# A change to a kernel

A Trainium2 kernel in raw Bass. Each change is traced through the code before it is run; then its result is given, and at the end why.

## The inputs

From the reference program:

~~~python
D_MODEL = 1024
BATCH = 1
SEQ = 512
DEPTH = 2
MLA_HEADS = 8
MLA_NOPE_DIM = 128
MLA_ROPE_DIM = 64
MLA_V_DIM = 128
MLA_Q_RANK = 384
MLA_KV_RANK = 256
ROPE_THETA = 10000.0
SWA_Q_HEADS = 16
SWA_KV_HEADS = 4
SWA_HEAD_DIM = 64
WINDOW = 128
REL_BUCKETS = 32
REL_MAX_DIST = 128
D_FF = 4 * D_MODEL
BLOCK = 128
LN_EPS = 1e-5
RMS_EPS = 1e-6
DEPTH_2 = 1
CONV_W = D_MODEL // 2
N_HEADS = 8
HEAD_DIM = (D_MODEL - CONV_W) // N_HEADS
ATTN_W = N_HEADS * HEAD_DIM
IN_COLS = 3 * CONV_W + 3 * ATTN_W
CONV_K = 3
D_FF_2 = 2816
PLE_DIM = 256
DILATED_PAIRS = ((128, 1), (512, 4), (2048, 16))
EPS = 1e-6
_drawn_inputs = setup_inputs
def setup_inputs(seed=0):
    out = dict(first_inputs(seed))
    for name, value in second_inputs(seed + 1).items():
        if name != "x":
            out[name + "_2"] = value
    return out
def setup_inputs(seed=0):
    import zlib
    import numpy as np
    out = dict(_drawn_inputs(seed))
    spreads = {}
    factors = {'mla_g_q': 8.0,
     'mla_g_kv': 8.0,
     'swa_sinks': 8.0,
     'rel_bias': 3.158,
     'conv_b_2': 8.0,
     'q_norm_g_2': 4.221,
     'k_norm_g_2': 4.064,
     'ffn_conv_b_2': 8.0,
     'g_ple_2': 21.594}
    for name, (base, spread) in spreads.items():
        noise = np.random.default_rng([zlib.crc32(name.encode()), seed]).standard_normal(out[name].shape)
        drawn = base * np.exp(spread * noise) if base else spread * noise
        out[name] = __import__('jax').numpy.asarray(drawn.astype(out[name].dtype))
    for name, factor in factors.items():
        out[name] = (out[name] * factor).astype(out[name].dtype)
    return out
~~~

## The kernel

This version passes the check below. Parts that the changes do not touch are left out, as marked.

~~~python
from contextlib import ExitStack
import numpy as np
import concourse.bass as bass
from concourse import mybir
ALU = mybir.AluOpType
ACT = mybir.ActivationFunctionType
F32 = mybir.dt.float32
F32R = mybir.dt.float32r
P = 128
T = 512
D = 1024
KT = D // P
BANK = 512
SLAB = 2048
# ... lines 15 to 18 left out
HEAD_SCALE = 64.0 ** -0.5
# ... lines 20 to 34 left out
MIX_ATT = 103
PLE_PROJ = 105
FFN_A, FFN_A_DOWN = 106, 118
# ... lines 38 to 40 left out
FF_A, FF_B = 12, 10
# ... lines 42 to 44 left out
SUM_READY = {"mla_q": 1, "mla_kv": 2, "ln": 2, "conv": 19, "ffn": 20, "ple": 21}
# ... lines 46 to 48 left out
X_IN, MLA_O, LN_0, LN_1, SWA_O, LN_2, LN_3, MIX_Y, FFN_X, PLE_X = 0, 8, 16, 32, 48, 56, 72, 88, 96, 104
# ... lines 50 to 55 left out
def place(g):
    if g in THIRDS:
        return 2
    return (g + sum(g > n for n in THIRDS)) % 2
# ... lines 60 to 87 left out
        self.tiles = [list(range(first[i], i + 1)) for i in range(4)]
# ... lines 89 to 106 left out
CAUSAL, BAND = Heads(False), Heads(True)
def program(nc, slabs, x_t, ple_t, vecs, rel_bias, onehot, line_mask, rope, mats, causal, dilated, out):
    ctx = ExitStack()
    with ctx:
# ... lines 111 to 115 left out
        w_hi = [keep(f"w_hi{s}", [P, SLAB], F32R) for s in range(2)]
        w_lo = [keep(f"w_lo{s}", [P, SLAB], F32R) for s in range(2)]
# ... lines 118 to 123 left out
        tmp = keep("tmp", [P, 2, 2, T])
# ... lines 125 to 141 left out
        ps = ctx.enter_context(nc.psum_tensor("ps", [P, 8, BANK], F32))
        floors = [0]
        def part(floor, *specs):
            made = []
            with ExitStack() as shared:
                if floor:
                    floors[0] += 1
                    shared.enter_context(nc.sbuf_tensor(f"floor{floors[0]}", [P, floor], F32))
# ... lines 150 to 184 left out
        p_raw, p_hi, p_lo, mix_part, _ = part(
# ... lines 186 to 190 left out
        h_hi, h_lo, top = part(0, ("h_hi", [P, FF_A, T], F32R), ("h_lo", [P, FF_A, T], F32R))
        gate, gconv, silu, ffh, top = part(
            top, ("gate", [P, 2, T + 2], F32), ("gconv", [P, 2, T], F32), ("silu", [P, 2, T], F32),
            ("ffh", [P, 2, T], F32))
# ... lines 195 to 202 left out
        cast_hi, cast_lo = sem("cast_hi"), sem("cast_lo")
        slab_done = sem("slab_done")
        slab_read = sem("slab_read")
        act_ready = sem("act_ready")
        x_landed = [sem(f"x_landed{i}") for i in range(len(PIECES))]
        x_hi = sem("x_hi")
        const_landed, p_landed = sem("const_landed"), sem("p_landed")
        eps_set, warm_set = sem("eps_set"), sem("warm_set")
        act_link, dve_link = sem("act_link"), sem("dve_link")
        sq_done = sem("sq_done")
        sum_ready, mean_done = sem("sum_ready"), sem("mean_done")
# ... lines 214 to 225 left out
        v_zeroed, u_zeroed = sem("v_zeroed"), sem("u_zeroed")
# ... lines 227 to 230 left out
        ff_step, h_ready = sem("ff_step"), sem("h_ready")
        proj_done, proj_read = sem("proj_done"), sem("proj_read")
        part_done, part_read = sem("part_done"), sem("part_read")
        last_done, last_read = sem("last_done"), sem("last_read")
        p_split, sig_done, out_ready, stored = (sem("p_split"), sem("sig_done"),
                                                          sem("out_ready"), sem("stored"))
        class Attention:
            def __init__(self, name, heads, score_banks, trans_bank, ahead):
                self.h, self.score_banks, self.trans_bank, self.ahead = heads, score_banks, trans_bank, ahead
                self.scored = sem(name + "_scored")
                self.biased = sem(name + "_biased")
# ... lines 242 to 255 left out
        dil = Attention("dil", CAUSAL, [0, 0], 3, 1)
# ... lines 257 to 263 left out
        def head_values(g, e):
            b = banks(g)
            return ps[:, b:b + 2, :].rearrange("p t (x e c) -> p (t x) e c", e=2, c=64)[:, :, e, :]
        assert all(slab_width(g) == SLAB for g in range(SWA_KV, FFN_A_DOWN))
        def banks(g):
            flip = MLA_OUT <= g < MLP0 or g >= MIX_OUT
            return 2 * ((g + flip) % 2)
# ... lines 271 to 278 left out
        def last_bank(n):
            return (banks(PLE_GATE + 3), banks(PLE_GATE + 3) + 1, 4)[n]
        def att_bank(t):
            return (0, 1, 2, 7, 3, 4, 5, 6)[t]
        def out_banks(g):
            return 4 if g - 2 in AFTER_NORM else banks(g)
        block = ctx.enter_context(nc.Block())
        @block.sync
        def _(sp):
# ... lines 288 to 294 left out
                sp.dma_start(dst, src).then_inc(const_landed, 16)
            with sp.Fori(1, SLABS // 2) as n:
                for s in range(2):
                    sp.wait_ge(cast_lo, n * 2 + (s - 1))
                    sp.dma_start(stage[s][:, :], slabs[bass.ds(n * 2 + s, 1)].rearrange("a p w -> p (a w)"))\
                      .then_inc(landed[s], 16)
        @block.gpsimd
        def _(pool):
            nc.gpsimd.memset(tmp[:, 0, 0, 0:3 * P], 0.0).then_inc(warm_set, 1)
            nc.gpsimd.memset(eps[:, 0:1], LN_EPS).then_inc(eps_set, 1)
            nc.gpsimd.memset(eps[:, 1:2], RMS_EPS).then_inc(eps_set, 1)
            pool.wait_ge(slab_done, SWA_KV + 1)
            for v in (sv_hi, sv_lo):
# ... lines 308 to 316 stand in the diff
        @block.scalar
        def _(act):
            links = [0]
            def link(ins):
                links[0] += 1
                ins.then_inc(act_link, 1)
                act.wait_ge(act_link, links[0])
            def cast(g, more=0, width=None):
                if g >= SLABS:
                    return
                s, p, w = g % 2, place(g), width or slab_width(g)
                act.wait_ge(landed[s], 16 * (g // 2 + s) + more * 8)
                if g >= 2:
                    act.wait_ge(slab_done, place_free(g) + more)
                nc.scalar.activation(w_hi[p][:, 0:w], stage[s][:, 0:w], ACT.Copy).then_inc(cast_hi, 1)
# ... lines 332 to 335 left out
            def rstd_copy(name, dst, bank):
                act.wait_ge(spread_done, NORM[name])
                nc.scalar.activation(dst[:, :], ps[:, bank, :], ACT.Copy).then_inc(rstd_ready, 1)
            def load_table(func):
                link(nc.scalar.activation(table_mark[:, :], eps[:, 0:1], func))
            def exps(a, prob, u, sink=None):
                h = a.h
                for k, i in enumerate(h.order):
                    n = 4 * (u % 16) + i
                    act.wait_ge(a.biased, 4 * u + k + 1)
# ... lines 346 to 352 left out
            def turn_hi(a, pt_hi, u):
                for n, w in enumerate(a.h.segments):
# ... lines 355 to 357 left out
                    nc.scalar.activation(pt_hi[:, BANK * n:BANK * n + w], ps[:, a.trans_bank + n, 0:w],
                                         ACT.Copy).then_inc(a.turn_hi, 1)
# ... lines 360 to 362 left out
            load_table(ACT.Copy)
            for p, (a, b) in enumerate(PIECES):
                c = slice(2 * P * a, 2 * P * b)
                act.wait_ge(first_landed[p], 16)
                nc.scalar.activation(w_hi[0][:, c], stage[0][:, c], ACT.Copy)\
                    .then_inc(first_hi if p < len(PIECES) - 1 else cast_hi, 1)
                act.wait_ge(x_landed[p], 16)
                nc.scalar.activation(act_hi[:, a:b, :], y[:, a:b, :], ACT.Copy).then_inc(x_hi, 1)
# ... lines 371 to 377 left out
            for j in range(3):
                g = MLA_IN + j
                b = banks(g)
                act.wait_ge(slab_done, g + 1)
                if j < 2:
                    nc.scalar.activation(c_raw[:, 2 * j:2 * j + 2, :], ps[:, b:b + 2, :], ACT.Copy)
                    nc.scalar.activation(tmp[:, j, :, :], ps[:, b:b + 2, :], ACT.Square).then_inc(c_read, 1)
                else:
                    act.wait_ge(c_split, 1)
                    nc.scalar.activation(rope_raw[:, :], ps[:, b + 1, :], ACT.Copy).then_inc(rope_in, 1)
                    nc.scalar.activation(c_raw[:, 4, :], ps[:, b, :], ACT.Copy)
                    nc.scalar.activation(tmp[:, 0, 0, :], ps[:, b, :], ACT.Square).then_inc(c_read, 1)
                cast(g + 2)
            root("mla", 8)
            for t in range(5):
                act.wait_ge(c_full, t + 1)
                nc.scalar.activation(c_hi[:, t, :], c_raw[:, t, :], ACT.Copy).then_inc(c_split, 1)
            act.wait_ge(rope_out, 1)
            nc.scalar.activation(kr_hi[:, :], rope_cos[:, :], ACT.Copy).then_inc(rope_hi, 1)
            for half in range(2):
                g = MLA_HALF + 4 * half
                for p in range(2):
# ... lines 400 to 409 left out
                    nc.scalar.activation(qr_hi[:, p, :], rope_cos[:, :], ACT.Copy).then_inc(rope_hi, 1)
                for p, dst in ((2, kn_hi), (3, mv_hi)):
                    b = 4 * (p - 2)
                    act.wait_ge(slab_done, g + p + 1)
                    for q in range(2):
                        nc.scalar.activation(dst[:, 2 * q:2 * q + 2, :], ps[:, b + 2 * q:b + 2 * q + 2, :],
                                             ACT.Copy).then_inc(proj_hi, 1)
# ... lines 417 to 419 left out
                def mla_out(u):
                    act.wait_ge(mla.mixed, u + 1)
                    nc.scalar.activation(act_hi[:, u, :], ps[:, 6 + u % 2, :], ACT.Copy).then_inc(mla.out_hi, 1)
# ... lines 423 to 437 left out
            def layer_norm(first, n, gain, beta, last=False):
# ... lines 439 to 441 left out
                nc.scalar.activation(tmp[:, 0, :, :], y[:, 0:2, :], ACT.Square).then_inc(sq_done, 1)
# ... lines 443 to 447 left out
                def squares(h, j):
# ... lines 449 to 520 left out
            nc.scalar.activation(halves(swa_k_hi[:, :, :]), by_halves(banks(g)), ACT.Copy).then_inc(proj_hi, 1)
# ... lines 522 to 538 left out
            def swa_out(t):
                act.wait_ge(swa.out_read, t + 1)
                nc.scalar.activation(o_hi[:, t, :], (stat, rstd)[t % 2][:, :], ACT.Copy).then_inc(swa.out_hi, 1)
# ... lines 542 to 544 left out
            for p in range(8):
                if p == 1:
                    act.wait_ge(swa.biased, 16)
                    load_bias(8, 4, strips_landed)
                elif p == 3:
                    act.wait_ge(swa.biased, 32)
# ... lines 551 to 562 left out
                elif p == 7:
                    act.wait_ge(swa.biased, 64)
# ... lines 565 to 570 left out
                nc.scalar.activation((sum1, sum2)[p % 2][:, :], ps[:, 4, :], ACT.Copy).then_inc(den_copied, 1)
# ... lines 572 to 576 left out
            for p in range(4):
                act.wait_ge(act_ready, LN_3 + 8 + 2 * p + 2)
                if p >= 2:
                    act.wait_ge(mix_sq, p - 1)
                nc.scalar.activation(tmp[:, p % 2, :, :], y[:, 2 * p:2 * p + 2, :], ACT.Square).then_inc(sq_done, 1)
# ... lines 582 to 587 left out
            def conv_squares(i):
                act.wait_ge(conv_done, i + 1)
                nc.scalar.activation(tmp[:, 1, :, :], yc[:, 2 * i:2 * i + 2, :], ACT.Square).then_inc(sq_done, 1)
            conv_squares(0)
            def conv_hi(t):
                act.wait_ge(conv_done, 2 + t + 1)
                nc.scalar.activation(o_hi[:, t, :], yc[:, t, :], ACT.Copy).then_inc(mix_hi, 1)
            def qk_hi(half, p):
                g = (DIL_A, DIL_B)[half]
                dst, raw, scale = ((dq_hi, tmp[:, 0, :, :], HEAD_SCALE), (dk_hi, k_raw, 1.0))[p]
                act.wait_ge(slab_read, g + p + 1)
                nc.scalar.activation(tmp[:, 1, :, :], raw, ACT.Square).then_inc(qk_sq, 1)
# ... lines 600 to 602 left out
                elif half:
                    conv_hi(2)
                if half and p:
                    root("k1", 16)
# ... lines 607 to 613 left out
                nc.scalar.activation(dst[:, :, :], raw, ACT.Copy, scale=scale).then_inc(proj_hi, 1)
            def v_hi(half):
                g = (DIL_A, DIL_B)[half]
                act.wait_ge(slab_read, g + 3)
                nc.scalar.activation(dv_hi[:, :, :], tmp[:, 0, :, :], ACT.Copy).then_inc(proj_hi, 1)
            def dil_out(u):
                r, t = 64 * (u % 2), u // 2
                act.wait_ge(dil.mixed, u + 1)
                nc.scalar.activation(o_hi[r:r + 64, 4 + t, :], ps[r:r + 64, 6, :], ACT.Copy,
                                     scale=vec[r:r + 64, VEC["g_oa"] + t:VEC["g_oa"] + t + 1])\
                    .then_inc(dil.out_hi, 1)
# ... lines 625 to 627 left out
            def dil_head(u):
                if u % 4 < 3:
                    exps(dil, d_prob, u + 1)
# ... lines 631 to 637 left out
            exps(dil, d_prob, 0)
            for u in range(4):
# ... lines 640 to 642 left out
                elif u == 2:
                    cast(DIL_B)
                turn_hi(dil, d_pt_hi, u)
# ... lines 646 to 648 left out
            load_table(ACT.Sqrt)
            conv_squares(1)
            root("conv")
            qk_hi(1, 0)
            qk_hi(1, 1)
            load_table(ACT.Exp)
            conv_hi(3)
            v_hi(1)
            exps(dil, d_prob, 4)
            cast(MIX_OUT + 1)
            for u in range(4, 8):
                dil_head(u)
                turn_hi(dil, d_pt_hi, u)
# ... lines 662 to 677 stand in the diff
            def proj_part(n):
                t, m = PROJ_PARTS[n]
                b = att_bank(t)
                if n < 4:
                    act.wait_ge(proj_done, n + 1)
                else:
                    act.wait_ge(slab_done, PLE_PROJ + 1)
                nc.scalar.activation(proj[:, t:t + m, :], ps[:, b:b + m, :], ACT.Copy)\
# ... lines 686 to 693 stand in the diff
            for n in range(3):
                proj_part(n)
            rms_out(slab_read, MIX_ATT + 2, [6, 7], 3, "g_ffn")
            for n in range(3, 5):
                proj_part(n)
            cast(FFN_A + 1)
            cast(FFN_A + 2)
            root("ffn")
            load_table(ACT.Silu)
            rstd_copy("ffn", rstd, 7)
            for rnd, (first, down, before, count) in enumerate(((FFN_A, FFN_A_DOWN, 0, FF_A),
                                                                (FFN_B, FFN_B_DOWN, FF_A, FF_B))):
                def gated(b, more, tile):
                    act.wait_ge(conv_done, 6 + before + b + 1 + more)
                    nc.scalar.activation(silu[:, b, :], gconv[:, b, :], ACT.Silu).then_inc(silu_done, 1)
                    act.wait_ge(ffh_done, before + b + 1 + more)
                    nc.scalar.activation(h_hi[:, tile, :], ffh[:, b:b + 1, :], ACT.Copy).then_inc(ffh_hi, 1)
# ... lines 711 to 715 left out
                with act.Fori(1 if rnd == 0 else 0, count // 2) as i:
# ... lines 717 to 719 left out
                if rnd == 0:
                    for j in range(8):
                        cast(down + j + 2)
# ... lines 723 to 749 left out
        def _(dve):
# ... lines 751 to 755 left out
            def split(dst, src, hi):
                return nc.vector.tensor_tensor(dst, src, f32(hi), ALU.subtract)
            def split_scaled(dst, src, scale, hi, op=ALU.mult):
                return nc.vector.scalar_tensor_tensor(dst, src, scale, f32(hi), op, ALU.subtract)
            def cast(g, more=0, width=None):
                if g >= SLABS:
                    return
                s, p, w = g % 2, place(g), width or slab_width(g)
                dve.wait_ge(cast_hi, g + 1 + more)
                split(w_lo[p][:, 0:w], stage[s][:, 0:w], w_hi[p][:, 0:w]).then_inc(cast_lo, 1)
# ... lines 766 to 769 left out
            def invert_root(name, width=4, at=0):
                v, s, r, q = (x[:, at:at + width] for x in (tok_v, tok_s, tok_r, tok_q))
                dve.wait_ge(std_ready, NORM[name])
                if name in ("mix", "attn", "ffn", "ple"):
# ... lines 774 to 781 left out
            def bias(a, prob, u, table, floor=None):
# ... lines 783 to 786 left out
                for m, group in enumerate(h.groups):
                    dve.wait_ge(a.scored, scored_before(a, u, m) + 1)
                    for i in group:
                        bank, c = h.place[i]
                        w, n = h.width[i], 4 * (u % 16) + i
                        nc.vector.tensor_tensor_reduce(
                            prob[:, u % 2, h.off[i]:h.off[i] + w], ps[:, at + bank, c:c + w], table(w),
                            -1.0, HUGE if floor is None else floor, ALU.add, ALU.min,
                            negmax[:, n:n + 1]).then_inc(a.biased, 1)
# ... lines 796 to 818 left out
            def sums(tiles, squares, squared, first, last, with_mean):
                for dst, parts, wait in ((sum1, [y[:, t, :] for t in tiles], False), (sum2, squares, True)):
                    if dst is sum1 and not with_mean:
                        continue
                    if wait:
                        dve.wait_ge(sq_done, squared)
                    if first and len(parts) == 2:
                        ins = nc.vector.tensor_tensor(dst[:, :], parts[0], parts[1], ALU.add)
                        parts = []
                    elif first:
                        ins = nc.vector.tensor_copy(dst[:, :], parts[0])
                        parts = []
                    for k, part in enumerate(parts):
                        ins = nc.vector.tensor_tensor(dst[:, :], dst[:, :], part, ALU.add)
                        if k < len(parts) - 1:
                            link(ins)
                    if last:
                        ins.then_inc(sum_ready, 1)
                    else:
                        link(ins)
# ... lines 839 to 848 left out
            def layer_norm(first, n, scaled=False, last=False):
# ... lines 850 to 857 left out
                def add_half(h, j):
# ... lines 859 to 863 left out
                    add(2 * j, c, half_banks(banks(g), h), scaled).then_inc(slab_read if h else half_read, 1)
                def half_sums(h, j):
# ... lines 866 to 872 left out
                    if j == 3:
                        ins.then_inc(sum_ready, 1)
# ... lines 875 to 879 left out
                    if j == 3:
                        ins.then_inc(sum_ready, 1)
# ... lines 882 to 905 left out
                def lo(h, p):
                    c = half_cols(h)
                    dve.wait_ge(norm_hi, 8 * n + 4 * h + p + 1)
                    if last:
                        for t in (2 * p, 2 * p + 1):
                            split_scaled(act_lo[:, t, c], y[:, t, c], col("g_mix", t), act_hi[:, t, c])\
                                .then_inc(act_ready, 1)
                    else:
                        pair_ = slice(2 * p, 2 * p + 2)
                        split(act_lo[:, pair_, c], y[:, pair_, c], act_hi[:, pair_, c]).then_inc(act_ready, 2)
# ... lines 916 to 970 left out
            for p, (a, b) in enumerate(PIECES):
# ... lines 972 to 977 left out
                split(w_lo[0][:, c], stage[0][:, c], w_hi[0][:, c]).then_inc(cast_lo if last else first_lo, 1)
                dve.wait_ge(x_hi, p + 1)
                split(act_lo[:, a:b, :], y[:, a:b, :], act_hi[:, a:b, :]).then_inc(act_ready, b - a)
# ... lines 981 to 1004 left out
            nc.vector.tensor_tensor(sum1[:, :], sum1[:, :], tmp[:, 1, 0, :], ALU.add).then_inc(sum_ready, 1)
            nc.vector.tensor_copy(sum2[:, :], tmp[:, 1, 1, :]).then_inc(slab_read, 1)
# ... lines 1007 to 1009 left out
            nc.vector.tensor_tensor(sum2[:, :], sum2[:, :], tmp[:, 0, 0, :], ALU.add).then_inc(sum_ready, 1)
            nc.vector.tensor_copy(negmax[:, 0:1], tmp[:, 0, 0, 0:1]).then_inc(slab_read, 1)
# ... lines 1012 to 1018 left out
            for t in range(5):
                bank, gain = (4, col("g_q", t)) if t < 3 else (5, col("g_kv", t - 3))
                nc.vector.scalar_tensor_tensor(c_raw[:, t, :], c_raw[:, t, :], gain, ps[:, bank, :],
                                               ALU.mult, ALU.mult).then_inc(c_full, 1)
                if t:
                    dve.wait_ge(c_split, 1 + t)
                    split(c_lo[:, t - 1, :], c_raw[:, t - 1, :], c_hi[:, t - 1, :]).then_inc(c_ready, 1)
            dve.wait_ge(c_split, 6)
            split(c_lo[:, 4, :], c_raw[:, 4, :], c_hi[:, 4, :]).then_inc(c_ready, 1)
# ... lines 1028 to 1030 left out
            split(kr_lo[:, :], rope_cos[:, :], kr_hi[:, :]).then_inc(rope_lo, 1)
            for half in range(2):
                g = MLA_HALF + 4 * half
                for p in range(2):
# ... lines 1035 to 1041 left out
                    split(qr_lo[:, p, :], rope_cos[:, :], qr_hi[:, p, :]).then_inc(rope_lo, 1)
# ... lines 1043 to 1054 left out
                def mla_out(u):
                    dve.wait_ge(mla.out_hi, u + 1)
                    split(act_lo[:, u, :], ps[:, 6 + u % 2, :], act_hi[:, u, :]).then_inc(act_ready, 1)
# ... lines 1058 to 1072 left out
            split(halves(swa_k_lo[:, :, :]), by_halves(banks(g)), halves(swa_k_hi[:, :, :])).then_inc(slab_read, 1)
# ... lines 1074 to 1098 left out
            def swa_out(t):
                dve.wait_ge(swa.out_hi, t + 1)
                split(o_lo[:, t, :], (stat, rstd)[t % 2][:, :], o_hi[:, t, :]).then_inc(act_ready, 1)
# ... lines 1102 to 1175 left out
            def conv_out(t):
# ... lines 1177 to 1179 left out
                split(o_lo[:, t, :], yc[:, t, :], o_hi[:, t, :]).then_inc(act_ready, 1)
            def conv_tile(j):
# ... lines 1182 to 1192 left out
                else:
                    ins.then_inc(part_read, 1)
                    dve.wait_ge(part_read, j // 2 + 1)
# ... lines 1196 to 1201 left out
            def qk_full_out(half, p):
                raw, gain = ((tmp[:, 0, :, :], "qn_g"), (k_raw, "kn_g"))[p]
# ... lines 1204 to 1207 left out
            def qk_lo(half, p):
                hi, lo, raw, scale = ((dq_hi, dq_lo, tmp[:, 0, :, :], HEAD_SCALE), (dk_hi, dk_lo, k_raw, 1.0))[p]
                dve.wait_ge(proj_hi, DIL_HI + 3 * half + p + 1)
                split_scaled(lo[:, :, :], raw, scale, hi[:, :, :]).then_inc(dil_ready, 1)
            def v_out(half):
# ... lines 1213 to 1220 left out
                split(dv_lo[:, :, :], tmp[:, 0, :, :], dv_hi[:, :, :]).then_inc(dil_ready, 1)
# ... lines 1222 to 1224 left out
            def dil_out(u):
                r, t = 64 * (u % 2), u // 2
                dve.wait_ge(sq_done, SQUARED["dil"] + (u >= 4) + u + 1)
                split_scaled(o_lo[r:r + 64, 4 + t, :], ps[r:r + 64, 6, :],
                             vec[r:r + 64, VEC["g_oa"] + t:VEC["g_oa"] + t + 1],
                             o_hi[r:r + 64, 4 + t, :]).then_inc(dil.out_read, 1)
                if u % 2:
# ... lines 1232 to 1238 left out
                    dve.wait_ge(dil.out_read, u + 1)
                    nc.vector.tensor_copy(mark[:, :], sum2[:, 0:1]).then_inc(act_ready, 1)
            def mix_tile(j):
# ... lines 1242 to 1245 left out
                nc.vector.tensor_tensor(y[:, j, :], y[:, j, :], ps[:, 7, :], ALU.add)\
                    .then_inc(slab_read if j % 4 == 3 else part_read, 1)
# ... lines 1248 to 1266 left out
            divide(dil, d_prob, 0)
            conv_tile(1)
            for u in range(4):
# ... lines 1270 to 1273 left out
                elif u == 2:
                    conv_taps(1, 1)
                elif u == 3:
                    link(nc.vector.tensor_tensor(yc[:, 2, :], yc[:, 2, :], conv[:, 0, :], ALU.mult))
                if u < 3:
                    divide(dil, d_prob, u + 1)
                if u:
                    dil_out(u - 1)
                turn_lo(dil, d_pt_hi, d_pt_lo, u)
# ... lines 1283 to 1285 left out
                elif u == 2:
# ... lines 1287 to 1290 left out
            dve.wait_ge(sq_done, SQUARED["dil"] + 5)
            link(nc.vector.tensor_tensor(sum1[:, :], sum1[:, :], tmp[:, 1, 0, :], ALU.add))
            nc.vector.tensor_tensor(sum1[:, :], sum1[:, :], tmp[:, 1, 1, :], ALU.add).then_inc(sum_ready, 1)
# ... lines 1294 to 1306 left out
            dve.wait_ge(dil.turned, 3 * 4)
            qk_out(1, 1)
            conv_out(2)
            mean_squares("k1", 6, 1.0, 16)
            invert_root("k1", 16)
# ... lines 1312 to 1320 left out
            divide(dil, d_prob, 4)
            mix_tile(1)
            cast(MIX_OUT + 1)
            for u in range(4, 8):
                if u < 7:
                    dil_bias(u + 1)
                    mix_tile(2 * (u - 3))
                    divide(dil, d_prob, u + 1)
                if u > 4:
                    dil_out(u - 1)
                turn_lo(dil, d_pt_hi, d_pt_lo, u)
                if u < 7:
                    mix_tile(2 * (u - 3) + 1)
                if u == 5:
                    cast(MIX_ATT)
                elif u == 6:
                    cast(MIX_ATT + 1)
            dil_out(7)
            def rms_out(tiles, n, gain, squared):
                for k, t in enumerate(tiles):
                    dve.wait_ge(mix_hi, n_hi[0] + 1)
                    n_hi[0] += 1
# ... lines 1343 to 1359 stand in the diff
                else:
                    b = att_bank(2 * j)
# ... lines 1362 to 1372 stand in the diff
            cast(FFN_A + 2)
            dve.wait_ge(rstd_ready, RSTD["ffn"])
            dve.wait_ge(u_zeroed, 2)
            for rnd, (first, down, before, count) in enumerate(((FFN_A, FFN_A_DOWN, 0, FF_A),
                                                                (FFN_B, FFN_B_DOWN, FF_A, FF_B))):
                def gated(b, more, tile, tap):
                    at = before + b
                    bank = banks(first + b)
                    dve.wait_ge(slab_done, first + b + 1 + more)
                    nc.vector.tensor_tensor(gate[:, b, 2:T + 2], ps[:, bank, :], rstd[:, :], ALU.mult)\
                        .then_inc(ff_step, 1)
                    nc.vector.tensor_tensor(ffh[:, b, :], ps[:, bank + 1, :], rstd[:, :], ALU.mult)\
                        .then_inc(slab_read, 1)
# ... lines 1386 to 1398 left out
                    split(h_lo[:, tile, :], ffh[:, b:b + 1, :], h_hi[:, tile, :]).then_inc(h_ready, 1)
# ... lines 1400 to 1404 left out
                with dve.Fori(1 if rnd == 0 else 0, count // 2) as i:
                    for b in range(2):
                        gated(b, i * 2, bass.ds(i * 2 + b, 1),
                              lambda name, k: vec[:, bass.ds(i * 2 + (VEC[name] + k * 22 + before + b), 1)])
                        cast(first + b + 2, i * 2, SLAB)
                for j in range(8):
                    g = down + j
                    dve.wait_ge(slab_done, g + 1)
                    nc.vector.tensor_tensor(y[:, j, :], y[:, j, :], ps[:, banks(g), :], ALU.add)\
# ... lines 1414 to 1420 left out
            for j in range(3):
                b = banks(PLE_GATE + j)
# ... lines 1423 to 1441 left out
        def _(pe):
            def product(out, l_hi, l_lo, r_hi, r_lo, start, stop, shared=False):
                mm = nc.tensor.matmul
                mm(out, l_lo, r_hi, start=start, stop=False, skip_group_check=shared)
                mm(out, l_hi, r_hi, start=False, stop=False, skip_group_check=shared)
                return mm(out, l_hi, r_lo, start=False, stop=stop, skip_group_check=shared)
            def gemm(g, outs, kt, hi, lo, ready=None, more=0, free=None, at=0):
                s = place(g)
# ... lines 1450 to 1453 left out
                if g:
                    pe.wait_ge(cast_lo, g + 1 + more)
# ... lines 1456 to 1463 left out
            def plain(g, kt=KT, hi=act_hi, lo=act_lo, ready=None, more=0, n=2, free=None):
                b = out_banks(g)
                gemm(g, [ps[:, b + m, :] for m in range(n)], kt, hi, lo, ready, more, free)
            def act_tiles(gen):
                return lambda k: pe.wait_ge(act_ready, gen + k + 1)
            def half_gemm(g, h, hi, lo, ready=None):
                s, bank, c = place(g), out_banks(g) + h, half_cols(h)
                pe.wait_ge(cast_lo, g + 1)
# ... lines 1472 to 1480 left out
            def values(g, ready=None, tiles=range(4)):
                s, w = place(g), 2 * P
                pe.wait_ge(slab_read, g - 1)
                pe.wait_ge(cast_lo, g + 1)
# ... lines 1485 to 1506 left out
            def between(steps, then=None):
                def ready(k):
# ... lines 1509 to 1513 left out
            def score(a, u, operands, first):
                h, at = a.h, a.score_banks[u % 2]
                for m, group in enumerate(h.groups):
                    v = u - a.ahead
                    if v >= first:
                        read = 4 * v + sum(len(x) for x in h.groups[:m + 1])
                        pe.wait_ge(a.biased, read)
# ... lines 1521 to 1565 left out
            def first_tiles(k):
                piece = [a for a, b in PIECES].index(k) if k in [a for a, b in PIECES] else None
                if piece == len(PIECES) - 1:
                    pe.wait_ge(cast_lo, 1)
                elif piece is not None:
                    pe.wait_ge(first_lo, piece + 1)
                pe.wait_ge(act_ready, X_IN + k + 1)
# ... lines 1573 to 1582 left out
            pe.wait_ge(sum_ready, SUM_READY["mla_q"])
            token_sums(sum1, 4)
            pe.wait_ge(sum_ready, SUM_READY["mla_kv"])
# ... lines 1586 to 1606 left out
            for half in range(2):
                g = MLA_HALF + 4 * half
                if half:
                    pe.wait_ge(mla.biased, 16)
# ... lines 1611 to 1614 left out
                if half:
                    pe.wait_ge(mla.turn_lo, 3 * 4)
                    pe.wait_ge(act_ready, MLA_O + 4)
# ... lines 1618 to 1632 left out
                pe.wait_ge(cast_lo, g + 4)
# ... lines 1634 to 1649 left out
            def half_stats(n, h):
                bank = 5 + 2 * h
                for x, src in enumerate((sum1, sum2)):
                    pe.wait_ge(sum_ready, SUM_READY["ln"] + 4 * n + 2 * h + x + 1)
# ... lines 1654 to 1667 left out
            def before_norm(g, n, hi, lo, ready=None):
                pe.wait_ge(slab_read, g - 1)
                half_gemm(g, 0, hi, lo, ready).then_inc(half_done, 1)
                pe.wait_ge(slab_read, g)
                half_gemm(g + 1, 0, hi, lo).then_inc(half_done, 1)
                pe.wait_ge(half_read, 3 * n + 1)
                half_gemm(g + 2, 0, hi, lo).then_inc(half_done, 1)
                half_gemm(g, 1, hi, lo, between({5: lambda: half_stats(n, 0)})).then_inc(slab_done, 1)
                half_gemm(g + 1, 1, hi, lo, between({2: lambda: half_spread(n, 0)})).then_inc(slab_done, 1)
                pe.wait_ge(slab_read, g + 1)
                half_gemm(g + 2, 1, hi, lo).then_inc(slab_done, 1)
            def norm_tiles(gen, h):
                def ready(k):
                    if k % 2 == 0:
                        pe.wait_ge(act_ready, gen + 8 * h + k + 2)
# ... lines 1683 to 1692 left out
            def mlp(first, n, gen):
                def hidden(g, more):
                    return lambda k: pe.wait_ge(slab_read, g + k // 2 + 1 + more)
# ... lines 1696 to 1710 left out
            pe.wait_ge(mla.biased, 4 * 8)
# ... lines 1712 to 1748 left out
            def q_steps(j, steps):
                g, m = SWA_Q + 1 + j // 2, j % 2
                if 0 in steps:
                    if j >= 2:
                        q_free(j - 1)
                    pe.wait_ge(cast_lo, g + 1)
# ... lines 1755 to 1773 left out
            for p in range(8):
                if p < 7:
                    pe.wait_ge(swa.biased, 4 * (2 * p + 2))
# ... lines 1777 to 1786 left out
                elif p == 5:
                    q_free(5)
                    pe.wait_ge(cast_lo, SWA_OUT + 1)
# ... lines 1790 to 1809 left out
                elif p == 6:
                    pe.wait_ge(swa.biased, 64)
# ... lines 1812 to 1828 left out
            def dil_mix(u):
                if u % 4:
                    pe.wait_ge(dil.out_read, u)
# ... lines 1832 to 1850 left out
            def conv_sums():
                pe.wait_ge(sum_ready, SUM_READY["conv"])
                token_sums(sum1, 7).then_inc(tok_sums, 1)
            def k_sums(half):
                if half:
                    pe.wait_ge(dil.out_read, 4)
                    pe.wait_ge(rstd_ready, RSTD["conv"])
                head_sums(2 * half + 1, 6)
            def conv_steps(j, steps):
                g, m = CONV_B + j // 2, j % 2
                if 0 in steps:
                    if j == 0:
                        pe.wait_ge(qk_full, 2)
                    elif j % 2:
                        pe.wait_ge(part_read, j // 2 + 1)
                    else:
                        pe.wait_ge(slab_read, g)
                    pe.wait_ge(cast_lo, g + 1)
# ... lines 1869 to 1874 left out
            def mix_tile(j):
# ... lines 1876 to 1878 left out
                elif m:
                    pe.wait_ge(part_read, 3 + 3 * (j // 4) + m)
                else:
                    pe.wait_ge(slab_read, g)
                pe.wait_ge(cast_lo, g + 1)
                for k in range(4):
                    if j == 0:
                        pe.wait_ge(act_ready, MIX_Y + 2 + k + 1)
# ... lines 1887 to 1906 left out
            score(dil, 0, dil_operands, 0)
            conv_steps(1, range(8))
            pe.wait_ge(dil_ready, 3)
            for u in range(3):
                score(dil, u + 1, dil_operands, 0)
# ... lines 1912 to 1914 left out
                turn(dil, u, d_prob)
                conv_steps(2 + u, range(4, 8))
            dil_mix(2)
            turn(dil, 3, d_prob)
# ... lines 1919 to 1921 left out
            pe.wait_ge(dil.biased, 16)
            plain(g, ready=between({6: conv_sums}))
            pe.wait_ge(dil.turn_lo, 3 * 4)
            plain(g + 1, ready=between({1: lambda: spread("conv", 7).then_inc(spread_done, 1),
                                        3: lambda: head_sums(2, 4), 6: lambda: head_spread("q1", 4)}))
            values(g + 2, between({1: lambda: k_sums(1), 2: lambda: head_spread("k1", 6)}))
# ... lines 1928 to 1930 left out
            score(dil, 4, dil_operands, 4)
            mix_tile(1)
            pe.wait_ge(dil_ready, 3 + 3)
            for u in range(4, 7):
                score(dil, u + 1, dil_operands, 4)
# ... lines 1936 to 1938 left out
                turn(dil, u, d_prob)
                mix_tile(2 * (u - 3) + 1)
            dil_mix(6)
            turn(dil, 7, d_prob)
            pe.wait_ge(dil.biased, 4 * 8)
            pe.wait_ge(slab_read, MIX_ATT)
            pe.wait_ge(cast_lo, MIX_ATT + 1)
            att_steps(0, range(4), range(2))
            dil_mix(7)
            pe.wait_ge(act_ready, MIX_Y + 7)
            att_steps(0, range(4), (2,))
            pe.wait_ge(mix_sq, 8)
            pe.wait_ge(act_ready, MIX_Y + 8)
# ... lines 1952 to 1955 left out
            pe.wait_ge(dil.turn_lo, 3 * 8)
            pe.wait_ge(cast_lo, MIX_ATT + 2)
# ... lines 1958 to 1960 left out
            s = place(PLE_PROJ)
            pe.wait_ge(cast_lo, PLE_PROJ + 1)
            pe.wait_ge(p_split, 2)
            for n, (t, m) in enumerate(PROJ_PARTS):
                if t in (0, 4):
                    pe.wait_ge(part_read, 10 + t // 4)
                else:
                    pe.wait_ge(slab_read, MIX_ATT + 1 + t // 4)
                for x in range(t, t + m):
                    for k in range(2):
                        c = (k * KT + x) * P
                        last = product(ps[:, att_bank(x), :], w_hi[s][:, c:c + P], w_lo[s][:, c:c + P],
                                       p_hi[:, k, :], p_lo[:, k, :], k == 0, k == 1)
                last.then_inc(proj_done if n < 4 else slab_done, 1)
            for rnd, (first, down, before, count) in enumerate(((FFN_A, FFN_A_DOWN, 0, FF_A),
                                                                (FFN_B, FFN_B_DOWN, FF_A, FF_B))):
                if rnd == 0:
                    pe.wait_ge(proj_read, 4)
                    plain(first, ready=act_tiles(FFN_X))
                    pe.wait_ge(sum_ready, SUM_READY["ffn"])
                    token_sums(sum2, 7).then_inc(tok_sums, 1)
                    plain(first + 1, ready=between({2: lambda: spread("ffn", 7).then_inc(spread_done, 1)}))
# ... lines 1983 to 2002 stand in the diff
                if j == 0:
                    pe.wait_ge(sum_ready, SUM_READY["ple"])
                    token_sums(sum2, 7).then_inc(tok_sums, 1)
            s, g = place(PLE_GATE + 3), PLE_GATE + 3
            pe.wait_ge(slab_read, g - 1)
            pe.wait_ge(cast_lo, g + 1)
            for n, (m, c) in enumerate(LAST_PARTS):
                for k in range(KT):
                    w = (k * 2 + m) * P
                    last = product(ps[:, last_bank(n), 0:c.stop - c.start], w_hi[s][:, w:w + P], w_lo[s][:, w:w + P],
                                   act_hi[:, k, c], act_lo[:, k, c], k == 0, k == KT - 1)
                last.then_inc(last_done, 1)
def rope_table():
# ... lines 2016 to 2030 left out
def dilated_table():
    d = strip_distance()
    count = (d <= 128).astype(int) + (d % 4 == 0) + (d % 16 == 0)
    slopes = np.exp2(-np.arange(1, 9, dtype=np.float32))
    table = np.where((d >= 0) & (count > 0), np.log(np.maximum(count, 1)) - slopes[:, None, None] * d, MASKED)
# ... lines 2036 to 2052 left out
def pack_slabs(a):
# ... lines 2054 to 2077 left out
    zb, zc, zx, zq, zk, zv = np.split(a["w_in_2"][0], 6, 1)
# ... lines 2079 to 2085 left out
    gate, up, down = a["w_gate_2"][0], a["w_up_2"][0], a["w_down_2"][0]
    for before, count in ((0, FF_A), (FF_A, FF_B)):
# ... lines 2088 to 2098 left out
def pack_vectors(a):
    def tiles(v):
        return v.reshape(-1, P).T
    parts = {"g_q": tiles(a["mla_g_q"][0]), "g_kv": tiles(a["mla_g_kv"][0]), "g_mix": tiles(a["g_mix_2"][0]),
             "conv_w": tiles(a["conv_w_2"][0]), "conv_b": tiles(a["conv_b_2"][0]),
             "qn_g": tiles(np.tile(a["q_norm_g_2"][0], 2)), "kn_g": tiles(np.tile(a["k_norm_g_2"][0], 2)),
             "g_oc": tiles(a["g_out_conv_2"][0]), "g_oa": tiles(a["g_out_attn_2"][0]),
             "g_ffn": tiles(a["g_ffn_2"][0]), "fconv_w": tiles(a["ffn_conv_w_2"][0]),
# ... lines 2107 to 2142 left out
~~~

## The check

Each version is built for the chip and then run in the instruction-level simulator with its race detector on. The run must end, and the outputs must be finite and agree with the reference within bounds. A version can fail by a data race, a semaphore race, a deadlock, NaN or inf, wrong values, a read of memory that it has not written, or a refusal by the build. The simulator fills memory that was never written with NaN and refuses most reads of bytes that still belong to an earlier tile. The race detector takes semaphore waits and drains, with what follows from them, as order. Queue order serves between TensorE's matmuls and transposes, except in the row-tile case below; on another engine it does not order a compute instruction's write after an earlier compute instruction's read, whatever the distance. It also counts as data races, when nothing orders them, two engines on one PSUM bank and 32-partition quadrant, reads included; two matmuls from different row tiles of one tiling mode into one bank and quadrant; and two Pool instructions in which different Q7 cores both read or both write the same 16 partitions, the cores being counted from each operand's start partition. A wait on an engine's compute instruction covers its earlier compute instructions. Most reads of SBUF or PSUM bytes last written under another tensor's name are refused, padding included.

## Change 1, to the kernel above

~~~diff
--- before.py
+++ after.py
@@ -308,9 +308,6 @@
                 nc.gpsimd.memset(v[:, :, 64:128].bitcast(F32), 0.0).then_inc(v_zeroed, 1)
             pool.wait_ge(act_ready, LN_3 + 1)
             nc.gpsimd.memset(u_pad[:, :, 0:2], 0.0).then_inc(u_zeroed, 1)
-            pool.wait_ge(p_split, 1)
-            nc.gpsimd.tensor_tensor(p_lo[:, :, :], p_raw[:, :, :], p_hi[:, :, :].bitcast(F32), ALU.subtract)\
-                .then_inc(p_split, 1)
             pool.wait_ge(p_split, 2)
             pool.wait_ge(act_ready, FFN_X + 1)
             nc.gpsimd.memset(gate[:, :, 0:2], 0.0).then_inc(u_zeroed, 1)
@@ -662,16 +659,19 @@
                 if u == 5:
                     cast(MIX_ATT)
                 elif u == 6:
+                    act.wait_ge(dil.biased, 4 * 8)
+                    act.dma_start(p_raw[:, :, :], ple_t).then_inc(p_landed, 16)
                     cast(MIX_ATT + 1)
-            act.wait_ge(dil.biased, 4 * 8)
-            act.dma_start(p_raw[:, :, :], ple_t).then_inc(p_landed, 16)
             dil_out(7)
+            act.wait_ge(p_landed, 16)
+            nc.scalar.activation(p_hi[:, :, :], p_raw[:, :, :], ACT.Copy).then_inc(p_split, 1)
             def rms_out(read, count, tiles, n, gain):
                 act.wait_ge(read, count)
                 for t in tiles:
                     nc.scalar.activation(act_hi[:, t, :], y[:, t, :], ACT.Copy, scale=col(gain, t))\
                         .then_inc(mix_hi, 1)
-                nc.scalar.activation(tmp[:, n % 2, 0:len(tiles), :], y[:, tiles[0]:tiles[-1] + 1, :],
+                squares = p_raw if gain == "g_ffn" and n == 3 else tmp[:, n % 2, :, :]
+                nc.scalar.activation(squares[:, 0:len(tiles), :], y[:, tiles[0]:tiles[-1] + 1, :],
                                      ACT.Square).then_inc(sq_done, 1)
             root("attn")
             rstd_copy("attn", stat, 6)
@@ -686,8 +686,6 @@
                     .then_inc(proj_read if n < 4 else slab_read, 1)
             cast(PLE_PROJ)
             rms_out(part_read, 10, [0, 1], 0, "g_ffn")
-            act.wait_ge(p_landed, 16)
-            nc.scalar.activation(p_hi[:, :, :], p_raw[:, :, :], ACT.Copy).then_inc(p_split, 1)
             rms_out(slab_read, MIX_ATT + 1, [2, 3], 1, "g_ffn")
             rms_out(part_read, 11, [4, 5], 2, "g_ffn")
             cast(FFN_A)
@@ -1343,17 +1341,22 @@
                     split_scaled(act_lo[:, t, :], y[:, t, :], col(gain, t), act_hi[:, t, :])\
                         .then_inc(act_ready, 1)
                 last = tiles[-1] == KT - 1
-                sums(tiles, [tmp[:, n % 2, k, :] for k in range(len(tiles))], squared + n + 1, n == 0, last, False)
+                squares = p_raw if gain == "g_ffn" and n == 3 else tmp[:, n % 2, :, :]
+                sums(tiles, [squares[:, k, :] for k in range(len(tiles))], squared + n + 1, n == 0, last, False)
             n_hi = [4]
             mean_squares("attn", 6, 2.0)
             invert_root("attn")
+            dve.wait_ge(p_split, 1)
+            split(p_lo[:, :, :], p_raw[:, :, :], p_hi[:, :, :]).then_inc(p_split, 1)
             dve.wait_ge(rstd_ready, RSTD["attn"])
-            for j in range(4):
+            def att_out(j):
                 g = MIX_ATT + j // 2
                 if j % 2:
                     dve.wait_ge(slab_done, g + 1)
                 else:
                     dve.wait_ge(part_done, 10 + j // 2)
+                if j:
+                    dve.wait_ge(*((part_read, 10 + j // 2) if j % 2 else (slab_read, MIX_ATT + j // 2)))
                 if j == 1:
                     nc.vector.tensor_tensor(mix_part[:, 0, :], ps[:, att_bank(2), :], stat[:, :], ALU.mult)
                     link(nc.vector.tensor_tensor(mix_part[:, 1, :], ps[:, att_bank(3), :], stat[:, :], ALU.mult))
@@ -1362,11 +1365,18 @@
                     link(nc.vector.tensor_tensor(mix_part[:, :, :], ps[:, b:b + 2, :], pair(stat[:, :]), ALU.mult))
                 nc.vector.tensor_tensor(y[:, 2 * j:2 * j + 2, :], y[:, 2 * j:2 * j + 2, :], mix_part[:, :, :],
                                         ALU.add).then_inc(slab_read if j % 2 else part_read, 1)
-                if j == 0:
-                    cast(PLE_PROJ)
-                elif j == 3:
-                    cast(FFN_A)
+            def att_rms(j):
                 rms_out([2 * j, 2 * j + 1], j, "g_ffn", SQUARED["ffn"])
+            att_out(0)
+            att_out(1)
+            cast(PLE_PROJ)
+            att_rms(0)
+            att_out(2)
+            att_out(3)
+            cast(FFN_A)
+            att_rms(1)
+            att_rms(2)
+            att_rms(3)
             cast(FFN_A + 1)
             mean_squares("ffn", 7, 1.0)
             invert_root("ffn")
@@ -1983,20 +1993,10 @@
                 with pe.Fori(1 if rnd == 0 else 0, count // 2) as i:
                     for b in range(2):
                         plain(first + b, more=i * 2)
-                for k0, k1 in ((0, count - 2), (count - 2, count)):
-                    for g in (down, down + 1):
-                        if k0 == 0:
-                            pe.wait_ge(slab_read, g - 1)
-                            pe.wait_ge(cast_lo, g + 1)
-                        for k in range(k0, k1):
-                            pe.wait_ge(h_ready, before + k + 1)
-                            last = product(ps[:, banks(g), :], w_hi[place(g)][:, k * P:(k + 1) * P],
-                                           w_lo[place(g)][:, k * P:(k + 1) * P], h_hi[:, k, :], h_lo[:, k, :],
-                                           k == 0, k == count - 1)
-                        if k0:
-                            last.then_inc(slab_done, 1)
-                for j in range(2, 8):
-                    plain(down + j, kt=count, hi=h_hi, lo=h_lo, n=1)
+                for j in range(8):
+                    def hidden(k):
+                        pe.wait_ge(h_ready, before + k + 1)
+                    plain(down + j, kt=count, hi=h_hi, lo=h_lo, ready=hidden if j == 0 else None, n=1)
             for j in range(3):
                 steps = between({2: lambda: spread("ple", 7).then_inc(spread_done, 1)} if j == 1 else {})
                 plain(PLE_GATE + j, ready=act_tiles(PLE_X) if j == 0 else steps)
~~~

### Trace

1. The hunks, in order.
 - Pool: its `p_lo` subtract is removed. The wait on `p_split` 2 and the `gate` memset stay.
 - Scalar, dilated loop: the DMA into `p_raw` moves into `u == 6`. The `p_hi` cast moves to just after `dil_out(7)`.
 - Scalar `rms_out`: the squares of `g_ffn`, `n == 3` go to `p_raw` instead of `tmp[:, 1]`. The old `p_hi` cast goes.
 - Vector `rms_out`: it reads the same choice of buffer. A `p_lo` split is added before the `RSTD["attn"]` wait.
 - Vector: the loop over j becomes `att_out(j)` with new waits, and `att_rms(j)`. The new order is out 0, out 1, cast 105, rms 0, out 2, out 3, cast 106, rms 1, 2, 3.
 - TensorE: the interleaved first two down slabs become eight plain gemms, with `h_ready` waits in the first.

2. The early DMA: does it meet a missing wait or a late reader? At u = 6, `dil_head(6)` has 6 % 4 = 2 < 3, so it runs `exps(dil, d_prob, 7)`, whose waits reach `a.biased` 4*7+4 = 32. The moved `act.wait_ge(dil.biased, 4 * 8)` is therefore already met and cannot block. It orders the write after every bias instruction. What else shares the bytes depends on lines 150 to 184 and 186 to 190, left out. The old place came after `turn_hi(7)`, so an overlap with `d_prob` slot 1 would now matter. No printed line shows such an overlap, and the only explicit guard in either version is the bias count.

3. `p_hi` earlier: who may still use its bytes? `dil_out(7)` waits `dil.mixed` 8, which follows all dilated TensorE work, and with it the turned copies that feed it. The `p_landed` 16 wait covers the whole DMA, since the Trainium skill's DMA page says only the full 16 means that the data has landed. The projection on `o_hi` and `o_lo` continues, but the old `p_hi` cast, at `part_read` 10, also came before slab 104's products were all evacuated. Nothing printed makes this earlier place overlap live bytes.

4. `p_split`: ACT raises it to 1, and DVE waits for 1 and raises it to 2. The increments are ordered. TensorE and Pool wait for 2. The split has fp32 SBUF operands, `f32(hi)` is the helper already used for F32R operands, and all tiles have the same extents. DVE's wait needs ACT after `dil_out(7)`, and ACT there needs only `dil.mixed` 8 and the DMA. TensorE reaches `dil_mix(7)` without the split, so no cycle forms.

5. `mix_part` on Vector: a write after an earlier read on the same engine needs a wait. At j = 1 it is `part_read` 10, raised by `att_out(0)`. At j = 2 it is `slab_read` 104, raised by `att_out(1)`. At j = 3 it is `part_read` 11, raised by `att_out(2)`. These equal the counts that ACT's `rms_out` calls use (`part_read, 10`, `MIX_ATT + 1`, `part_read, 11`). Each increment sits on the `y` add that reads `mix_part`, so the next write is ordered.

6. Can ACT overwrite squares too soon? n = 0 uses `tmp[:, 0]` and n = 1 uses `tmp[:, 1]`. n = 2 uses `tmp[:, 0]` again after `part_read` 11. That comes from `att_out(2)`, which Vector issues after `att_rms(0)`, so the first squares have been read. n = 3 would have used `tmp[:, 1]` after `slab_read` 105, while `att_rms(1)` comes later on Vector, so the switch to `p_raw` is needed. `p_raw` has the two 512-wide tiles of 256 features, and `squares[:, 0:2, :]` fits.

7. Is `p_raw` free at n = 3? Its readers are ACT's `p_hi` cast and Vector's split. The split waits on the cast through `p_split` 1. ACT waits `slab_read` `MIX_ATT + 2` = 105, which `att_out(3)` raises after the split in the Vector queue, and a wait on an engine's compute instruction covers its earlier compute instructions. Both reads precede the write. Vector reads the squares after `sq_done` at `SQUARED["ffn"]` + 4; the number of `sq_done` increments is unchanged.

8. Does another name share `p_raw` in that later window? Pool's `gate[:, :, 0:2]` memset may run from `act_ready` `FFN_X + 1`, that is from `att_rms(0)`, before or beside ACT's n = 3 write. Were `gate` laid over `p_raw`, the two writes would race. The retained `pool.wait_ge(p_split, 2)` would suit such an overlap, since `p_raw` used to be dead at that count. `gate` starts after `h_hi` and `h_lo`, 2 × 12 × 512 × 4 = 49152 bytes from the floor of their part. The floor of `p_raw` is in left-out lines, so the overlap is not shown. It remains the largest open doubt.

9. Is there a cycle in the new order? Vector's cast 105 needs ACT's cast 105, issued before any `rms_out`. `att_rms(0)` needs ACT's n = 0, released by `att_out(0)`. `att_out(2)` and `att_out(3)` need TensorE on slab 104, whose weights were cast in the dilated loop. Vector's cast 106 needs ACT's cast 106, which follows n = 2 and so `att_out(2)`. ACT's cast 106 may also await a slot through `place_free`. Even if that slot were slab 105's, TensorE's `PLE_PROJ` needs `cast_lo` 106, `p_split` 2, `part_read` 11 and `slab_read` 105, all raised before Vector blocks at cast 106. `att_rms(3)` needs ACT past `proj_part` 0 to 2, that is `proj_done` 3, which TensorE reaches with those same counts. Then `cast(FFN_A + 1)` follows ACT's own. No cycle.

10. PSUM: `PLE_PROJ` overwrites banks 0 and 1 after `part_read` 10, 2 and 7 after `slab_read` 104, 3 and 4 after `part_read` 11, and 5 and 6 after 105. `att_out` still reads those banks under those counts, so no bank meets two engines.

11. Sums: `att_rms(0)` begins `sum2` with a two-input add, since `n == 0`, and the later ones add to it. Each non-final call ends in `link(ins)`, so consecutive calls are ordered. `last` at n = 3 raises `sum_ready` once. `mix_hi` is counted in the same tile order on both engines.

12. TensorE down slabs: for round 0, j = 0 is g = 118, with `hidden(k)` waiting `h_ready` 1, then 2, up to 12. Round 1 waits 13 up to 22. `plain` passes `ready` down to `gemm`, as `act_tiles` does. j = 1 to 7 follow in the same queue after the last `h_ready`. Slabs j = 2 to 7 already used `plain` with `n=1`, and `gemm` waits `cast_lo` g + 1. The removed waits on `slab_read` g - 1 and the `slab_done` increment must come from `gemm`, whose remaining lines are left out; the six old calls depended on the same ones. Each bank accumulates one group at a time.

13. Forecast: no printed line yields a failure. The riskiest new access is ACT's square into `p_raw`. Against its older readers it is closed by `act.wait_ge(read, count)` at 105. The layout of `p_raw` against `gate` and `d_prob` stays unseen and limits the confidence. A failure there would appear as a data race.

Verdict before the run: it passes the check (chance of passing: 62 in 100).

### Result

The version failed with a data race.

~~~text
RaceCondition: Single-core race (core 0)
WRITE(p_raw) without proper synchronization with prior op WRITE(gate) which is Pool instruction #11, but this WRITE is only synchronized with Pool instructions through #10.
Prior Instruction I-102 :  PL Memset wait:S[act_ready]>=97 out=[dt.float32@gate_set:[[1028, 128], [514, 2], [1, 2]]] mode=Const constant=0  update:S[u_zeroed]++1
Current Instruction I-1588 : ACT Activation out=[dt.float32@p_raw_set:[[1024, 128], [1, 1024]]] in=[dt.float32@y_set+3072:[[4096, 128], [1, 1024]], 0, 1, 0] func=ActivationFunctionType.Square  update:S[sq_done]++1
~~~

## Trying a fix

Step 8 found this: Pool's `gate` memset at `act_ready` 97 (`FFN_X + 1`) is unordered with ACT's n = 3 squares in `p_raw`. A wait on ACT would let the squares destroy the zeros; the memset must follow Vector's last read, at `SUM_READY["ffn"]`.

~~~diff
--- before.py
+++ after.py
@@ -310,5 +310,5 @@
             nc.gpsimd.memset(u_pad[:, :, 0:2], 0.0).then_inc(u_zeroed, 1)
             pool.wait_ge(p_split, 2)
-            pool.wait_ge(act_ready, FFN_X + 1)
+            pool.wait_ge(sum_ready, SUM_READY["ffn"])
             nc.gpsimd.memset(gate[:, :, 0:2], 0.0).then_inc(u_zeroed, 1)
         @block.scalar
~~~

Vector raises `sum_ready` to 20 on its last read of the n = 3 squares, after waiting for ACT's `sq_done`, so the memset follows both the write and the reads. That point also lies after `act_ready` 97. Vector waits for `u_zeroed` 2 only later, so no cycle forms, and the increment to 21 follows that wait. The remaining risk is a second fault in the unseen layout or in `gemm`. Chance of passing: 84 in 100.

The patched version passed the check.

The pass confirms that the memset, ordered after Vector's last read of the squares, cures the fault in the simulator; the patched version was not run on a chip. It gives up the memset's freedom to run beside `att_rms(1)` to `att_rms(3)`. The retained `pool.wait_ge(p_split, 2)` is now redundant. "must follow" holds only while the squares stay in `p_raw`. The TensorE rewrite was not tested alone.

## Why change 1 failed

The check's rule decides: a wait on a Pool instruction covers only the earlier ones and itself, and ACT had waited for none as late as the memset. Before the change the fourth squares went to `tmp[:, 1]`, so `p_raw`, which by the message shares bytes with `gate`, was dead when the memset ran.

A chip would be harmed, by the code: squares after the memset replace zero padding; a memset between their write and read loses squares. Not run on a chip.

The trace in hindsight. Step 8 went wrong in its weighing. It described the very pair, "the two writes would race", then left it at "so the overlap is not shown" and an open doubt, and step 13 forecast a pass.

The layout lines are indeed absent, but the printed code pointed to the overlap. In the passing kernel Pool itself raised `p_split` to 2 and next ran `pool.wait_ge(p_split, 2)` before the `gate` memset. The memset reads nothing, so such a wait on its own previous instruction suggests that it overwrites bytes which this subtract touched. `p_hi` and `p_lo` are still to be read by the projection on TensorE, which that memset does not await, so the likely candidate is `p_raw`. Step 8 noticed that the wait "would suit such an overlap" but did not ask what else it could be for.

Step 7 checked only the older readers of `p_raw` and left the new write's other neighbour to step 8. Its own counts hold, as do those of steps 5 and 6.

To carry over. When a change writes a buffer again after its former last use, find every wait that marked that buffer dead and the writes that wait released under other names. A wait by an engine on its own preceding instruction, before a write that does not read its result, can be a sign that the write reuses bytes which that instruction touched; where the next instruction reads the result, as after many of the `link` calls here, or where the wait serves a later instruction, as in `load_table`, it is no such sign.
